# A change to a kernel

A Trainium2 kernel in raw Bass for eight cores. Each change is traced through the code before it is run; then its result is given, and at the end why.

## The inputs

From the reference program:

~~~python
D_MODEL = 1024
BATCH = 2
SEQ = 16384
DEPTH = 2
DEC_BATCH = 8
DEC_SEQ = 16
PAST_LEN = 1024
CHUNK = 64
WINDOW = 128
N_WIN_CHUNKS = WINDOW // CHUNK
HEAD_DIM = 64
N_Q_HEADS = 8
N_KV_HEADS = 2
GROUP = N_Q_HEADS // N_KV_HEADS
ATTN_WIDTH = N_Q_HEADS * HEAD_DIM
KV_WIDTH = N_KV_HEADS * HEAD_DIM
POOL_WINDOWS = (2, 4, 8, 16)
N_POOL_GROUPS = 4
POOL_WIDTH = 512
POOL_GROUP_DIM = POOL_WIDTH // N_POOL_GROUPS
POOL_MAXW = max(POOL_WINDOWS)
POOL_HIST = POOL_MAXW - 1
N_BRANCHES = 2
IN_WIDTH = ATTN_WIDTH + 2 * KV_WIDTH + POOL_WIDTH + N_BRANCHES * D_MODEL
D_FF = 2816
CONV_WIDTH = 3
CONV_HIST = CONV_WIDTH - 1
EPS = 1e-6
NEG_INF = -1e30
kernel_name = "hybrid_streaming_swa_pool_convffn_step"
def setup_inputs(seed: int = 0) -> dict:
    key = jax.random.key(seed)
    ks = jax.random.split(key, 24)
    def nrm(k, shape, scale):
        return jax.random.normal(k, shape, jnp.float32) * scale
    return {
        'x_prompt': nrm(ks[0], (BATCH, SEQ, D_MODEL), 1.0),
        'x_sample': nrm(ks[1], (DEC_BATCH, DEC_SEQ, D_MODEL), 1.0),
        'cache_k': nrm(ks[2], (DEPTH, DEC_BATCH, WINDOW, N_KV_HEADS, HEAD_DIM), 1.0),
        'cache_v': nrm(ks[3], (DEPTH, DEC_BATCH, WINDOW, N_KV_HEADS, HEAD_DIM), 1.0),
        'state_pool': nrm(ks[4], (DEPTH, DEC_BATCH, POOL_HIST, POOL_WIDTH), 1.0),
        'state_conv': nrm(ks[5], (DEPTH, DEC_BATCH, CONV_HIST, 2 * D_FF), 1.0),
        'norm_mix': 1.0 + nrm(ks[6], (DEPTH, D_MODEL), 0.05),
        'w_in': nrm(ks[7], (DEPTH, D_MODEL, IN_WIDTH), D_MODEL ** -0.5),
        'q_norm': 1.0 + nrm(ks[8], (DEPTH, HEAD_DIM), 0.05),
        'k_norm': 1.0 + nrm(ks[9], (DEPTH, HEAD_DIM), 0.05),
        'sinks': nrm(ks[10], (DEPTH, N_Q_HEADS), 1.0),
        'w_pool': nrm(ks[11], (DEPTH, N_POOL_GROUPS, POOL_GROUP_DIM, POOL_GROUP_DIM), POOL_GROUP_DIM ** -0.5),
        'pool_scale': 1.0 + nrm(ks[12], (DEPTH, POOL_WIDTH), 0.05),
        'w_br_attn': nrm(ks[13], (DEPTH, ATTN_WIDTH, D_MODEL), ATTN_WIDTH ** -0.5),
        'w_br_pool': nrm(ks[14], (DEPTH, POOL_WIDTH, D_MODEL), POOL_WIDTH ** -0.5),
        'gate_bias': nrm(ks[15], (DEPTH, N_BRANCHES, D_MODEL), 0.01),
        'w_out': nrm(ks[16], (DEPTH, D_MODEL, D_MODEL), D_MODEL ** -0.5),
        'norm_ffn': 1.0 + nrm(ks[17], (DEPTH, D_MODEL), 0.05),
        'w_up': nrm(ks[18], (DEPTH, D_MODEL, 2 * D_FF), D_MODEL ** -0.5),
        'conv_w': nrm(ks[19], (DEPTH, CONV_WIDTH, 2 * D_FF), CONV_WIDTH ** -0.5),
        'conv_b': nrm(ks[20], (DEPTH, 2 * D_FF), 0.01),
        'w_down': nrm(ks[21], (DEPTH, D_FF, D_MODEL), D_FF ** -0.5),
    }
~~~

## The kernel

This version passes the check below. Parts that the changes do not touch are left out, as marked.

~~~python
from contextlib import ExitStack
import numpy as np
import concourse.bass as bass
import concourse.mybir as mybir
from concourse.bass_utils import run_bass_kernel_spmd
F32 = mybir.dt.float32
BF16 = mybir.dt.bfloat16
ACTF = mybir.ActivationFunctionType
ALU = mybir.AluOpType
NCORES = 8
D = 1024
KT = 8
OWN = 4096
HALO = 384
TS = 16
TP = HALO + OWN
TT = TP + TS
EPS = 1e-6
DFF = 2816
NCH = 44
NJ = 22
PVL = 222
NXS = 4
NFG = 9
FW = 480
N0 = HALO + TS
NE = 194 + TS
MIX_UNITS = [("kv", 2048), ("q", 4096), ("pin", 4096), ("eg0", 4096), ("eg1", 4096), ("eg2", 4096), ("eg3", 4096),
             ("bra", 4096), ("brp", 4096), ("out0", 4096), ("out1", 4096)]
FFN_UNITS = [(f"up{f}", 4096) for f in range(11)] + [(f"dn{u}", 4096 if u < 5 else 2048) for u in range(6)]
UNITS = MIX_UNITS + FFN_UNITS
SIZE = dict(UNITS)
NU = len(UNITS)
UIDX = {n: i for i, (n, _) in enumerate(UNITS)}
OFF_G = [0, 8]
OFF_GB = 16
OFF_PS = 32
OFF_CW = [36, 80, 124]
OFF_CB = 168
OFF_GQ = 212
OFF_GK = 213
OFF_SK = 214
class Banks:
    def __init__(self, n=8):
        self.n = n
        self.clock = 0
        self.rel = {b: b - n for b in range(n)}
        self.busy = set()
        self.old = {}
    def get(self):
        b = min((b for b in range(self.n) if b not in self.busy), key=lambda x: self.rel[x])
        self.busy.add(b)
        return b
    def pair(self):
        c = [b for b in range(0, self.n, 2) if b not in self.busy and b + 1 not in self.busy]
        if not c:
            c = [b for b in range(self.n - 1) if b not in self.busy and b + 1 not in self.busy]
        b = min(c, key=lambda x: max(self.rel[x], self.rel[x + 1]))
        self.busy |= {b, b + 1}
        return b
    def put(self, *bs):
        for b in bs:
            self.clock += 1
            self.busy.discard(b)
            self.rel[b] = self.clock
# ... lines 66 to 75 left out
    g.l, g.i, g.k, g.own, g.last, g.par = l, 0, f"{l}m0", False, False, 0
# ... lines 77 to 87 left out
        g.l, g.i, g.k, g.own, g.last, g.par = l, i, f"{l}m{i}", True, i == 8, i % 2
# ... lines 89 to 108 left out
        g.last = i == NFG - 1
# ... lines 110 to 122 left out
class Slots:
    def __init__(self):
        self.n = 0
        self.ends = {}
    def take(self, ended_by, slot=None):
        if slot is None:
            slot = self.n % NXS
            self.n += 1
        prev = self.ends.get(slot)
        self.ends[slot] = (f"xs{slot}", ended_by) if ended_by[0] == "st" else ("dve_xn", ended_by)
        return slot, prev
def order_of_work(mg, fg, nm):
    sl = Slots()
    out = []
    add = out.append
    ncast = [0]
    def cast():
        if ncast[0] < len(CASTS):
            add(("cast", ncast[0]))
            ncast[0] += 1
    def load(J, p, slot=None):
        J.slot[p], prev = sl.take((J.k, 2 * p + 1), slot)
        add(("load", J, p, prev))
    def rload(g, p, slot=None):
        g.slot[p], prev = sl.take(("st", g.k, p), slot)
        add(("rload", g, p, prev))
    def loads(J):
        for p in range(4):
            load(J, p)
    def scales(J):
        add(("root", J))
        for p in range(4):
            add(("scale", J, p))
    def projections(G, pooled=True):
        vs = [("v", G, t) for t in list(range(len(G.tiles))) + (["s"] if G.samp else [])]
        def p(j):
            return [("pin", G, j), ("win", G, j)] if pooled else []
        def d(j):
            return [("dT", G, j)] if pooled else []
        def q(c):
            return [("qk", G, c), ("sq", G, c)]
        return [q("k") + ([] if pooled else vs), p(3) + q(0) + [("rms", G, "k")], p(2) + q(1) + [("rms", G, 0)], p(1) + q(2) + [("rms", G, 1)] + d(3),
                q(3) + [("rms", G, 2)] + p(0), (vs[:2] if pooled else []) + [("rms", G, 3)] + (vs[2:] if pooled else []), d(2) + d(1) + d(0)
                + ([("pins", G)] if G.samp else []) + [("state", G)]]
    def att(G):
        n = len(G.att)
        steps = [[] for _ in range(2 * n + 1)]
        for a in range(n):
            steps[2 * a].append(("S", G, a))
            steps[2 * a + 1].append(("PV", G, a))
            steps[2 * a + 2].insert(0, ("T", G, a))
        return steps
    def att_close(*Gs):
        A = [(G, a) for G in Gs for a in range(len(G.att))]
        steps = []
        for i in range(len(A) + 2):
            steps.append(([("T",) + A[i - 2]] if 0 <= i - 2 < len(A) else []) + ([("PV",) + A[i - 1]] if 0 <= i - 1 < len(A) else [])
                         + ([("S",) + A[i]] if i < len(A) else []))
        return steps
    def att_wide(*Gs):
        A = [(G, a) for G in Gs for a in range(len(G.att))]
        steps = [[] for _ in range(2 * len(A) + 2)]
        for i, t in enumerate(A):
            steps[2 * i].append(("S",) + t)
            steps[2 * i + 2].insert(0, ("PV",) + t)
            steps[2 * i + 3].append(("T",) + t)
        return steps
    def mixer(l, i, steps):
        G, last = mg[l][i], i == 8
        job = nm[l, "f", 0] if last else nm[l, "m", i + 2] if 1 <= i <= 6 else None
        steps = list(steps)
        if last:
            for n in ("up0", "up1", "up2"):
                add(("wload", l, n))
        if job is not None:
            loads(job)
        for m in range(KT):
            add(("E", G, m))
            if steps:
                out.extend(steps.pop(0))
            if m in (1, 3, 5) and 1 <= i <= 7:
                cast()
            if job is not None:
                if 1 <= m <= 4:
                    add(("stat", job, m - 1))
                if m == 5:
                    add(("fold2", job))
                if m == 6:
                    add(("fold3", job))
            if last and m in (1, 3, 5):
                add(("wload", l, f"up{(m + 5) // 2}"))
                add(("wload", l, f"up{(m + 11) // 2}"))
        if last:
            add(("wload", l, "up9"))
            add(("wload", l, "up10"))
        if job is not None:
            scales(job)
        for p in range(4):
            rload(G, p)
        add(("F", G, 0, 0))
        while steps:
            out.extend(steps.pop(0))
        add(("F", G, 0, 1))
        for c in range(4):
            add(("Fx", G, c))
        add(("F", G, 1, 0))
        for c in range(4, 8):
            add(("Fx", G, c))
    def ffn_up(l, g, mid):
        for j in range(NJ):
            add(("up", g, j, 0))
            add(("up", g, j, 1))
            if j > 0:
                add(("gelu", g, j - 1))
            mid(j)
        add(("gelu", g, NJ - 1))
        if g.last or g.samp:
            add(("cstate", g))
    def ffn_down(l, g, job):
        add(("dn", g, 0, 0, 16))
        if job is not None:
            scales(job)
        for c in range(1, 4):
            add(("dn", g, c, 0, 16))
# ... lines 247 to 256 left out
    def head():
        G0, G1, G2 = mg[0][0:3]
        n0, n1, n2 = (nm[0, "m", i] for i in range(3))
        for p in range(4):
            add(("x2k", n0, p))
        scales(n0)
        add(("xe", G0))
        for p in range(4):
            add(("x2k", n1, p))
        out.extend([("qk", G0, "k"), ("root", n1), ("sq", G0, "k"), ("scale", n1, 0)])
        out.extend([("v", G0, t) for t in (0, 1, 2, "s")])
        out.extend([("scale", n1, 1), ("scale", n1, 2), ("rms", G0, "k")])
        for p in range(4):
            load(n2, p)
        for c in range(4):
            out.extend([("qk", G0, c), ("sq", G0, c)] + ([("rms", G0, c - 1)] if c else []))
        out.extend([("scale", n1, 3), ("qk", G1, "k"), ("sq", G1, "k"), ("rms", G0, 3), ("v", G1, 0), ("v", G1, 1), ("rms", G1, "k"),
                    ("v", G1, 2), ("v", G1, 3), ("wpt", 0)])
        steps = att_wide(G0)
        def piece(*stages):
            out.extend(stages)
            if steps:
                out.extend(steps.pop(0))
        piece(("qk", G1, 0), ("sq", G1, 0))
        piece(("pin", G0, 3), ("win", G0, 3), ("pin", G0, 2), ("win", G0, 2))
        out.extend([("rms", G1, 0)])
        piece(("qk", G1, 1), ("sq", G1, 1))
        add(("dT", G0, 3))
        piece(("pin", G0, 1), ("win", G0, 1), ("pin", G0, 0), ("win", G0, 0))
        out.extend([("rms", G1, 1), ("dT", G0, 2)])
        piece(("qk", G1, 2), ("sq", G1, 2))
        add(("stat", n2, 0))
        piece(("pin", G1, 3))
        out.extend([("rms", G1, 2), ("dT", G0, 1), ("stat", n2, 1)])
        piece(("qk", G1, 3), ("sq", G1, 3))
        out.extend([("dT", G0, 0), ("stat", n2, 2)])
        piece(("pin", G1, 2))
        out.extend([("rms", G1, 3), ("stat", n2, 3), ("fold2", n2)])
        piece(("pin", G1, 1))
        add(("fold3", n2))
        scales(n2)
        for j in (3, 2, 1):
            add(("win", G1, j))
        piece(("qk", G2, "k"), ("sq", G2, "k"))
        piece(("v", G2, 0), ("v", G2, 1), ("rms", G2, "k"), ("v", G2, 2), ("v", G2, 3))
        add(("dT", G1, 3))
        out.extend([("pins", G0), ("state", G0)])
        steps += [[]] * (2 - len(steps)) + att_wide(G1)
        piece(("qk", G2, 0), ("sq", G2, 0))
        piece(("pin", G1, 0), ("win", G1, 0))
        out.extend([("rms", G2, 0), ("dT", G1, 2)])
        piece(("qk", G2, 1), ("sq", G2, 1))
        add(("dT", G1, 1))
        piece(("pin", G2, 3), ("win", G2, 3))
        add(("rms", G2, 1))
        piece(("qk", G2, 2), ("sq", G2, 2))
        add(("dT", G1, 0))
        piece(("pin", G2, 2), ("win", G2, 2))
        add(("rms", G2, 2))
        piece(("qk", G2, 3), ("sq", G2, 3))
        piece(("pin", G2, 1), ("win", G2, 1))
        add(("rms", G2, 3))
        for f in range(4):
            add(("fold", 0, f))
        out.extend([("dT", G2, 3), ("pin", G2, 0), ("win", G2, 0)])
        steps += [[]] * (3 - len(steps))
        for j in (2, 1, 0):
            steps[2 - j] = steps[2 - j] + [("dT", G2, j)]
        return steps
    def change():
        g = fg[0][8]
        G0, G1, G2 = mg[1][0:3]
        n0, n1, n2 = (nm[1, "m", i] for i in range(3))
        def mid(j):
            if j == 0:
                loads(n1)
            if 1 <= j <= 4:
                add(("stat", n1, j - 1))
            if j == 6:
                add(("fold2", n1))
            if j == 7:
                add(("fold3", n1))
            if j == 8:
                scales(n1)
            if j == 10:
                loads(n0)
            if j in (11, 13, 15, 17):
                add(("stat", n0, (j - 11) // 2))
            if j == 18:
                add(("fold2", n0))
            if j == 19:
                add(("fold3", n0))
            if j in (3, 5, 7):
                add(("wload", 1, {3: "kv", 5: "q", 7: "pin"}[j]))
            if j == 13:
                add(("exp", 1))
        ffn_up(0, g, mid)
        add(("tables", 1))
        scales(n0)
        load(n2, 0, 4)
        load(n2, 1, 5)
# ... lines 358 to 375 left out
        steps = att_close(G0, G1)
        for c in range(4, 8):
# ... lines 378 to 384 left out
            if c == 6:
                add(("fold3", n2))
                out.extend([("win", G1, 3), ("win", G1, 2), ("win", G1, 1)])
            add(("dn", g, c, 11, NJ))
        for c in range(4, 8):
            add(("dnx", g, c))
        scales(n2)
        for n in ("eg0", "brp", "bra", "eg1", "out0", "eg2", "eg3", "out1"):
            add(("wload", 1, n))
        add(("dT", G1, 3))
        *parts, rest = projections(G2)
        for p in parts:
            if p[0][0:2] == ("pin", G2):
                if p[0][2] == 3:
                    out.extend([("dT", G1, 2), ("pin", G1, 0), ("win", G1, 0)])
                if p[0][2] == 2:
                    add(("dT", G1, 1))
                if p[0][2] == 1:
                    add(("dT", G1, 0))
            out.extend(p)
            if steps:
                out.extend(steps.pop(0))
        while steps:
            out.extend(steps.pop(0))
        for f in range(4):
            add(("fold", 1, f))
        out.extend(rest)
    for l in range(2):
        begun = head() if l == 0 else []
        for i in range(9):
            steps = begun if i == 0 else att(mg[l][i + 1]) if i < 8 else []
            mixer(l, i, steps)
            if 1 <= i <= 6:
                for p in projections(mg[l][i + 2]):
                    out.extend(p)
        add(("corr", l))
        for g in fg[l]:
            if l == 0 and g.last:
                change()
                continue
            job = None if g.last else nm[l, "f", g.i + 1]
            def mid(j):
                if g.i == 0 and j % 2 == 0 and j >= 10:
                    add(("wload", l, f"dn{j // 2 - 5}"))
                if l == 0 and g.i > 0 and j in (2, 6, 10):
                    cast()
                if job is not None:
                    if j == 9:
                        loads(job)
                    if j in (11, 13, 15, 17):
                        add(("stat", job, (j - 11) // 2))
                    if j == 18:
                        add(("fold2", job))
                    if j == 20:
                        add(("fold3", job))
            ffn_up(l, g, mid)
            ffn_down(l, g, job)
    return out
CASTS = [(0, n) for n, _ in FFN_UNITS] + [(1, n) for n, _ in UNITS]
BASE = 16512
END = 229344
def build(marks, final):
    nc = bass.Bass("TRN2", target_bir_lowering=False)
    def din(name, shape, dt=F32):
        return nc.dram_tensor(name, list(shape), dt, kind="ExternalInput").ap()
    def dout(name, shape, dt=F32):
        return nc.dram_tensor(name, list(shape), dt, kind="ExternalOutput").ap()
# ... lines 452 to 456 left out
    expA_d = din("expA", [128, 8, 128])
    expB_d = din("expB", [128, 8, 128])
# ... lines 459 to 476 left out
    xm = [nc.dram_tensor(f"xm{l}", [KT, 128, TT], F32, kind="Internal").ap() for l in range(2)]
    x1 = nc.dram_tensor("x1", [KT, 128, TT], F32, kind="Internal").ap()
    wb = nc.dram_tensor("wb", [2 * NU, 128, 4096], BF16, kind="Internal").ap()
    with ExitStack() as es:
        off = {}
        def tile(name, shape, dt, at_):
            n = (int(np.prod(shape[1:])) * (4 if dt == F32 else 2) + 31) // 32 * 32
            off[name] = (at_, at_ + n)
            assert at_ + n <= END, name
            return nc.alloc_sbuf_tensor_at(name, list(shape), dt, offset=at_)
        top = [BASE]
        def sb(name, shape, dt):
            t = tile(name, shape, dt, top[0])
            top[0] = off[name][1]
            return t
# ... lines 492 to 512 left out
        def mixw(n):
            wt[n] = sb("w_" + n, [128, SIZE[n]], BF16)
# ... lines 515 to 520 left out
        expAB = [sb(f"exp{i}", [128, 8, 128], F32) for i in range(2)]
        PT = [sb(f"PT{i}", [128, 2, 1024], BF16) for i in range(2)]
        pinb = [sb(f"pinb{i}", [128, 528], F32) for i in range(3)]
        win = [sb(f"win{i}", [128, 528], F32) for i in range(2)]
# ... lines 525 to 555 left out
        dT0 = sb("dT0", [128, 4, 512], BF16)
        qT = sb("qT", [128, 4, 512], BF16)
        mixw("out1")
        mixT = sb("mixT", [128, KT, 512], BF16)
        M = off["mixT"][0]
        onesf = tile("onesf", [128, 128], F32, off["aT0"][0])
        srt = [tile(f"srt{i}", [128, 512], F32, off[f"tg0{i}"][0]) for i in range(2)]
        sq = [tile(f"sq{i}", [128, 512], BF16, off[f"tg1{i}"][0]) for i in range(2)]
        wraw = tile("wraw", [128, 512], F32, off["atok0"][0])
        xst = [tile("xst0", [128, KT, N0], F32, M + 8192 - KT * N0 * 4), tile("xst1", [128, KT, 512], F32, off["w_out0"][0])]
        mixE = tile("mixE", [128, KT, NE], BF16, M)
        xE = tile("xE", [128, KT, NE], BF16, M + 8192 - 2 * KT * NE)
        q1 = [tile("q1a", [128, 4, 512], BF16, off["w_out1"][0]), tile("q1b", [128, 4, 384], BF16, off["xE"][0] - 3072)]
        pq0 = tile("pq0", [128, 4, 16 + HALO - 190], F32, M - 4096)
        xs += [tile(f"xsl{4 + i}", [128, 2, 512], F32, off["w_eg0"][0] + 4096 * i) for i in range(2)]
        top[0] = U0
        for n, sz in FFN_UNITS[:11]:
            wt[n] = sb("w_" + n, [128, sz], BF16)
        ug = [sb(f"ug{i}", [128, FW], F32) for i in range(3)]
        uv = [sb(f"uv{i}", [128, FW], F32) for i in range(3)]
        assert early <= top[0]
        for n, sz in FFN_UNITS[11:]:
            wt[n] = sb("w_" + n, [128, sz], BF16)
        actT = sb("actT", [128, NJ, FW], BF16)
        assert top[0] <= off["q1b"][0], (top[0], off["q1b"])
        psb = es.enter_context(nc.psum_tensor("psb", [128, 8, 512], F32))
        def pvc(l, o, n=1):
            return pv[:, l * PVL + o: l * PVL + o + n]
        def wv(n, k):
            return wt[n][:, 0:SIZE[n]].rearrange("p (k c) -> p k c", k=k)
        mg = [mixer_groups(l) for l in range(2)]
        fg = [ffn_groups(l) for l in range(2)]
        xn, aT, dT = [xn0, xn1], [aT0, aT1], [dT0, dT1]
        for l in range(2):
            for g in mg[l]:
# ... lines 591 to 593 left out
                g.X = g.eX = xn[b]
                g.off = g.qo = 0
                g.eA, g.eD, g.eM, g.q = aT[b], dT[b], mixT, qT
                if g.i == 0:
                    g.off = g.qo = g.C0
                    g.eX, g.eD, g.eM, g.q = xE, dE, mixE, qE
                    g.kx, g.vx = kg0, Vg0
                else:
# ... lines 602 to 619 left out
        nm = {}
        for l in range(2):
            for g in mg[l]:
                J = nm[l, "m", g.i] = Norm()
# ... lines 624 to 626 left out
            for g in fg[l]:
                J = nm[l, "f", g.i] = Norm()
# ... lines 629 to 636 left out
        AG = order_of_work(mg, fg, nm)
        dram = {"xT": xT, "x1": x1, "xm0": xm[0], "xm1": xm[1]}
        def stored_by(src, t, n):
            if src == "xT":
                return []
            gs, segs = (mg[int(src[2])], "rsegs") if src[1] == "m" else (fg[0], "osegs")
            return [g for g in gs for (a, b, u) in (g.rsegs if segs == "rsegs" else g.osegs) if u < t + n and t < u + b - a]
        def rows(x, p, t, n):
            return x[2 * p:2 * p + 2, :, t:t + n].rearrange("k p t -> p k t")
        sems, value, bank = {}, {}, {}
        def sem(name):
            if name not in sems:
                sems[name] = es.enter_context(nc.semaphore(name))
            return sems[name]
        def up(name, key, n=1):
            value[name] = value.get(name, 0) + n
            marks[name, key] = value[name]
            return sem(name), n
        def at(name, key):
            assert not final or (name, key) in marks, (name, key)
            return sem(name), marks.get((name, key), 0)
        sq_turn = {it[1:]: i for i, it in enumerate([it for it in AG if it[0] == "sq"])}
        sq_at = list(sq_turn)
        pin_turn = {it[1:]: i for i, it in enumerate([it for it in AG if it[0] == "pin"])}
        pin_at = list(pin_turn)
        pb_at = [x for x in pin_at if x[0] is not mg[0][0]]
        pb_turn = {x: i for i, x in enumerate(pb_at)}
        def pin_tile(G, j):
            return pq0[:, j, :] if G is mg[0][0] else pinb[pb_turn[G, j] % 3]
        att_turn = {it[1:]: i for i, it in enumerate([it for it in AG if it[0] == "S"])}
        mix_turn = {it[1:]: i for i, it in enumerate([it for it in AG if it[0] == "E"])}
        mix_at = list(mix_turn)
        G0_, GL = mg[0][0], mg[0][8]
        def span_of(G, c):
            return 0 if c == "k" else G.C0
        def flat(G):
            return G.i < 3
        PB = Banks()
        def pe(e):
            def take(key, *ended):
                b = PB.get()
                bank[key] = b
                old = PB.old.get(b)
                PB.old[b] = ended
                return b, old
            def sum_squares(J, kk):
                e.wait_ge(*at("dve_x2" if J.keep == 0 and kk % 2 else "act_x2", (J.k, kk)))
                e.matmul(out=psb[:, bank["n", J.k], J.A:J.B], lhsT=onesf[:, :], rhs=sqx[kk % 3][:, J.A:J.B],
                         start=kk == 0, stop=kk == 7).then_inc(*up("pe_x2", (J.k, kk)))
            e.wait_ge(*at("dve_const", 0))
            for it in AG:
                k, G = it[0], it[1]
                if k == "x2k":
# ... lines 690 to 694 left out
                    if J.keep == 0:
                        sum_squares(J, 2 * p)
                        sum_squares(J, 2 * p + 1)
                elif k == "root" and G.keep is None:
                    b, old = take(("n", G.k), "dve_xn", (G.k, 7))
                    if old:
# ... lines 701 to 706 left out
                elif k == "qk":
# ... lines 708 to 713 left out
                    if G.first and c == 0 and G.l == 0:
                        e.wait_ge(*at("w0_q_a", 0))
                        e.wait_ge(*at("w0_q_b", 0))
                    elif G.first and c in ("k", 0):
# ... lines 718 to 720 left out
                    X, O = (G.X, 0) if c == "k" else (G.eX, G.off)
# ... lines 722 to 776 left out
                elif k == "S":
                    a = it[2]
                    col, n, q0, nkc, kp, vp, kc, vc = G.att[a]
                    if a == 0:
                        e.wait_ge(*at("dve_qk", (G.k, 3)))
                    if nkc == TS:
                        e.wait_ge(*at("kcache", G.l))
                    for X, (kx, nk) in enumerate(((kp, 128), (kc, nkc))):
# ... lines 785 to 790 left out
                        for g in range(2):
                            ins = e.matmul(out=psb[0:nk, b + g, 0:4 * n].rearrange("p (h q) -> p h q", h=4),
                                           lhsT=kx[g * 64:(g + 1) * 64, 0:nk],
                                           rhs=G.q[g * 64:(g + 1) * 64, 0:4, col - G.qo:col - G.qo + n], start=True, stop=True)
                        ins.then_inc(*up("pe_s", (G.k, a, X)))
                        PB.put(b, b + 1)
                elif k == "PV":
# ... lines 798 to 806 left out
                    if a == 0:
                        e.wait_ge(*at("dve_v", (G.k, "s" if G.samp else len(G.tiles) - 1)))
                        if G.i < 2:
                            e.wait_ge(*at("pool_ones", G.l))
# ... lines 811 to 848 left out
                elif k == "E":
# ... lines 850 to 867 left out
                    for a in (1, 0):
# ... lines 869 to 879 left out
                        if m == 0 and a == 0:
                            e.wait_ge(*at("dve_aT", (G.k, len(G.att) - 1)))
                            if G.i == 0:
                                e.wait_ge(*at(f"w{G.l}_bra", G.l))
# ... lines 884 to 946 left out
        def act(e):
# ... lines 948 to 954 left out
            for it in AG:
# ... lines 956 to 967 left out
                elif k == "stat":
# ... lines 969 to 973 left out
                    e.wait_ge(*at(f"xs{s}", ("ld", J.k, p)))
                    if J.zero is not None:
                        e.wait_ge(*at("pool_zero", (J.k, p)))
                    for h in range(2):
# ... lines 978 to 981 left out
                        e.activation(out=sqx[b][:, J.A:J.B], in_=xs[s][:, h, J.A:J.B],
                                     func=ACTF.Square).then_inc(*up("act_x2", (J.k, kk)))
                elif k == "fold2":
                    e.wait_ge(*at(f"{G.adds}_x2s", (G.k, 7)))
                    for h in range(2):
                        e.activation(out=sqx[1][64 - h * 64:128 - h * 64, G.A:G.B], in_=sqx[0][h * 64:64 + h * 64, G.A:G.B],
                                     func=ACTF.Copy).then_inc(*up("act_fold", (G.k, h)))
                elif k == "fold3":
                    e.wait_ge(*at(f"{G.adds}_hl", (G.k, "sub")))
                    e.activation(out=nhl[0:64, 0, G.A:G.B], in_=nhl[0:64, 1, G.A:G.B],
                                 func=ACTF.Copy).then_inc(*up("act_hl", G.k))
                elif k == "root":
                    o = psb[:, bank["n", G.k], G.A:G.B]
                    if G.keep is None:
                        e.wait_ge(*at("pe_norm", G.k))
                    else:
                        e.wait_ge(*at("pe_x2", (G.k, 7)))
                    e.activation(out=o, in_=o, func=ACTF.Ln, bias=epst[:, 0:1], scale=1.0).then_inc(*up("act_nl", G.k))
                    e.wait_ge(*at("act_nl", G.k))
                    e.activation(out=o, in_=o, func=ACTF.Exp, scale=-0.5).then_inc(*up("act_root", G.k))
                elif k == "sq":
                    c = it[2]
                    a, n = span_of(G, c), sq_turn[G, c]
                    if c == "k" and G.i >= 3:
                        e.wait_ge(*at("dve_mix", (mg[G.l][G.i - 2].k, 7)))
                    if G.l == 1 and G.first and c == "k":
                        e.wait_ge(*at("pool_mul", ("0f8", NJ - 3)))
                        e.wait_ge(*at("dve_mul", ("0f8", NJ - 1)))
                    if n >= 2:
                        e.wait_ge(*at("pe_rms", (sq_at[n - 2][0].k, sq_at[n - 2][1])))
                    e.wait_ge(*at("pe_qk", (G.k, c)))
                    e.activation(out=sq[n % 2][:, a:G.N], in_=psb[:, bank["qk", G.k, c], a:G.N],
                                 func=ACTF.Square).then_inc(*up("act_sq", (G.k, c)))
                elif k == "rms":
                    c = it[2]
                    a, n = span_of(G, c), sq_turn[G, c]
                    if n >= 2:
                        e.wait_ge(*at("dve_qk", (sq_at[n - 2][0].k, sq_at[n - 2][1])))
                    e.wait_ge(*at("pe_rms", (G.k, c)))
                    r = srt[n % 2][:, a:G.N]
                    e.activation(out=r, in_=psb[:, bank["rms", G.k, c], a:G.N], func=ACTF.Ln, bias=epst[:, 0:1],
                                 scale=1.0).then_inc(*up("act_ln", (G.k, c)))
                    e.wait_ge(*at("act_ln", (G.k, c)))
                    e.activation(out=r, in_=r, func=ACTF.Exp, scale=-0.5).then_inc(*up("act_rt", (G.k, c)))
                elif k == "pin":
                    j = it[2]
                    pb, b = pin_tile(G, j), bank["pin", G.k, j]
                    if pb_turn.get((G, j), 0) >= 3:
                        P, pj = pb_at[pb_turn[G, j] - 3]
# ... lines 1031 to 1046 left out
                elif k == "S":
                    a = it[2]
                    n, nkc = G.att[a][1], G.att[a][3]
                    for X, nk in ((0, 128), (1, nkc)):
                        b = bank["s", G.k, a, X]
                        o = psb[0:nk, b:b + 2, 0:4 * n]
                        e.wait_ge(*at("pe_s", (G.k, a, X)))
                        e.activation(out=o, in_=o, func=ACTF.Exp, scale=0.125).then_inc(*up("act_exp", (G.k, a, X)))
                elif k == "fold":
                    l, f = it[1:]
                    e.wait_ge(*at("pe_fold", (l, f, 1)))
                    e.activation(out=wv("brp", 4)[:, f, 0:512], in_=psb[:, bank["fo", l, f, 0], :],
                                 func=ACTF.Copy).then_inc(*up("act_br", (l, f)))
                elif k == "E":
                    m = it[2]
                    n = mix_turn[G, m]
                    if n == 0:
                        e.wait_ge(*at("dve_hgb", 0))
                    if m == 0 and G.i + 1 < 9:
                        e.wait_ge(*at("dve_qk", (mg[G.l][max(2, G.i + 1)].k, 3)))
                    if n >= 2:
                        P, pm = mix_at[n - 2]
                        e.wait_ge(*at("dve_mix", (P.k, pm)))
                    for a in range(2):
                        e.wait_ge(*at("pe_gate", (G.k, m, a)))
                        c = G.l * 16 + a * 8 + m
                        e.activation(out=tg[a][n % 2][:, G.C0:G.N], in_=psb[:, bank["g", G.k, m, a], G.C0:G.N], func=ACTF.Tanh,
                                     bias=hgb[:, c:c + 1], scale=0.5).then_inc(*up("act_tanh", (G.k, m, a)))
                elif k == "up":
                    j, h = it[2:]
                    b = bank["up", G.k, j, h]
                    n = (G.l * NFG + G.i) * NJ + j
# ... lines 1079 to 1082 left out
                    e.activation(out=(uv if h else ug)[n % 3][:, 0:G.NN], in_=psb[:, b, 2:G.NP], func=ACTF.Identity,
                                 bias=pvc(G.l, OFF_CB + c), scale=pvc(G.l, OFF_CW[2] + c)).then_inc(*up("act_ev", (G.k, j, h)))
                    if G.last or G.samp:
                        if j == 0 and h == 0 and G.l == 1:
                            e.wait_ge(*at("st_hs" if G.samp else "st_hp", 0))
                        o, lo = (hpo, G.n) if G.last else (hso, G.NP - 2)
                        e.activation(out=o[:, c, :], in_=psb[:, b, lo:lo + 2], func=ACTF.Copy).then_inc(*up("act_st", (G.k, j, h)))
                elif k == "gelu":
# ... lines 1091 to 1096 left out
                elif k == "wload":
# ... lines 1098 to 1110 left out
                    elif n in ("kv", "q", "pin"):
                        e.wait_ge(*at("pe_up", ("0f8", {"kv": 1, "q": 3, "pin": 5}[n], 1)))
                    elif n == "eg0":
                        e.wait_ge(*at("dve_xn", (mg[1][2].k, 3)))
# ... lines 1115 to 1128 left out
        def add_squares(e, J, p):
            for h in range(2):
                kk = 2 * p + h
                if kk == 0:
                    continue
                e.wait_ge(*at("act_x2", (J.k, kk)))
                if kk > 1:
                    e.wait_ge(*at(f"{J.adds}_x2s", (J.k, kk - 1)))
                e.tensor_tensor(out=sqx[0][:, J.A:J.B], in0=sqx[0][:, J.A:J.B], in1=sqx[1 + kk % 2][:, J.A:J.B],
                                op=ALU.add).then_inc(*up(f"{J.adds}_x2s", (J.k, kk)))
        def halves_of_sum(e, J):
            A, B = J.A, J.B
            e.wait_ge(*at("act_fold", (J.k, 1)))
            e.tensor_tensor(out=sqx[0][:, A:B], in0=sqx[0][:, A:B], in1=sqx[1][:, A:B],
                            op=ALU.add).then_inc(*up(f"{J.adds}_hl", (J.k, "sum")))
            if J in norm_before:
                e.wait_ge(*at("pe_norm", norm_before[J].k))
            e.wait_ge(*at(f"{J.adds}_hl", (J.k, "sum")))
            e.tensor_copy(out=nhl[:, 1, A:B], in_=sqx[0][:, A:B]).then_inc(*up(f"{J.adds}_hl", (J.k, "high")))
            e.wait_ge(*at(f"{J.adds}_hl", (J.k, "high")))
            e.tensor_tensor(out=nhl[:, 0, A:B], in0=sqx[0][:, A:B], in1=nhl[:, 1, A:B],
                            op=ALU.subtract).then_inc(*up(f"{J.adds}_hl", (J.k, "sub")))
        def dve(e):
# ... lines 1152 to 1159 left out
            for it in AG:
# ... lines 1161 to 1190 left out
                elif k == "xe":
                    e.wait_ge(*at("dve_xn", (G.k, 7)))
                    e.tensor_copy(out=xE[:, :, 0:G.N - G.C0], in_=G.X[:, :, G.C0:G.N]).then_inc(*up("dve_xe", G.k))
                elif k == "rms":
                    c = it[2]
                    r, b = srt[sq_turn[G, c] % 2], bank["qk", G.k, c]
                    if c == "k" and G.i >= 3:
                        P = mg[G.l][G.i - 1]
                        e.wait_ge(*at("pe_s", (P.k, len(P.att) - 1, 1)))
                    if c == "k" and G.l == 1 and (G.samp or G.last):
                        e.wait_ge(*at("st_kn" if G.samp else "st_kp", 0))
# ... lines 1202 to 1208 left out
                    for (lo, hi, dst) in to:
                        ins = e.scalar_tensor_tensor(out=dst, in0=psb[:, b, lo:hi], scalar=pvc(G.l, OFF_GK if c == "k" else OFF_GQ),
                                                     in1=r[:, lo:hi], op0=ALU.mult, op1=ALU.mult)
                    ins.then_inc(*up("dve_qk", (G.k, c)))
                elif k == "v":
                    t = it[2]
                    n = TS if t == "s" else 128
                    src = psb[0:n, bank["v", G.k, t], 0:128]
                    if t == 0 and G.i >= 3:
                        P = mg[G.l][G.i - 1]
                        e.wait_ge(*at("pe_pv", (P.k, len(P.att) - 1)))
                    if t == "s" or (G.last and t == 3):
                        if (G.l, t) != (0, "s"):
# ... lines 1222 to 1293 left out
                elif k == "PV":
                    a = it[2]
                    n, pi, b = G.att[a][1], att_turn[G, a] % 2, bank["pv", G.k, a]
                    O = psb[0:n, b:b + 2, 0:260].rearrange("p g (h e) -> p g h e", h=4)
# ... lines 1298 to 1309 left out
                elif k == "T":
# ... lines 1311 to 1313 left out
                    e.wait_ge(*at("pe_t", (G.k, a)))
                    e.tensor_copy(out=G.eA[:, :, col - G.off:col - G.off + n], in_=o[:, 0:4, 0:n]).then_inc(*up("dve_aT", (G.k, a)))
                elif k == "fold":
                    l, f = it[1:]
# ... lines 1318 to 1342 left out
                elif k == "up":
# ... lines 1344 to 1346 left out
                    b = bank["up", G.k, j, h]
                    e.wait_ge(*at("act_st" if G.last or G.samp else "act_ev", (G.k, j, h)))
                    e.scalar_tensor_tensor(out=u, in0=psb[:, b, 1:1 + G.NN], scalar=pvc(G.l, OFF_CW[1] + c), in1=u,
                                           op0=ALU.mult, op1=ALU.add).then_inc(*up("dve_tap1", (G.k, j, h)))
# ... lines 1351 to 1384 left out
        for (G, j) in pin_at:
            win_first[G, j] = 1 - z
            z = win_last[G, j] = (1 - z + j) % 2
        def first_load(e, n, parts=1):
            h = SIZE[n] // parts
            for i in range(parts):
                e.dma_start(out=wt[n][:, i * h:(i + 1) * h], in_=wun[UIDX[n], :, i * h:(i + 1) * h]).then_inc(*up(f"w0_{n}_{'ab'[i]}" if parts > 1 else "w0_" + n, 0, 16))
        def pool(e):
# ... lines 1393 to 1410 left out
            for it in AG:
# ... lines 1412 to 1421 left out
                elif k == "win":
# ... lines 1423 to 1425 left out
                    if G.own:
                        P = mg[G.l][G.i - 1]
# ... lines 1428 to 1435 left out
                    for s in range(j + 1):
# ... lines 1437 to 1443 left out
                        if s == 0 and i > 0:
                            Q, qj = pin_at[i - 1]
                            e.wait_ge(*at("pool_win", (Q.k, qj, qj)))
                        if s > 0:
                            e.wait_ge(*at("pool_win", (G.k, j, s - 1)))
                        e.tensor_tensor(out=win[z][:, lo:16 + n], in0=cur[:, lo:16 + n], in1=cur[:, lo - d:16 + n - d],
                                        op=ALU.add).then_inc(*up("pool_win", (G.k, j, s)))
                        cur, z = win[z], 1 - z
                    if G.l == 1 and G.i == 0 and j == 3:
                        e.wait_ge(*at("st_ph", 0))
                    e.tensor_copy(out=phist[:, j, :], in_=pb[:, n:n + 16]).then_inc(*up("pool_ph", (G.k, j)))
                elif k == "E" and G.l == 0 and G.i == 0 and it[2] == 0:
                    e.wait_ge(*at("pe_s", (mg[0][1].k, len(mg[0][1].att) - 1, 1)))
                    e.wait_ge(*at("dve_dT", (G.k, 0)))
                    first_load(e, "out1")
                elif k == "cast":
                    n = it[1]
                    l, u = CASTS[n]
                    i = l * NU + UIDX[u]
                    if n >= 4:
                        e.wait_ge(*at(f"cast{n % 4}", CASTS[n - 4]))
                    e.dma_start(out=wb[i, :, 0:SIZE[u]], in_=wun[i, :, 0:SIZE[u]]).then_inc(*up(f"cast{n % 4}", (l, u), 16))
                elif k == "corr":
                    l = it[1]
                    w0, w1, hs = pvc(l, OFF_CW[0], NCH), pvc(l, OFF_CW[1], NCH), hists[l]
# ... lines 1469 to 1502 left out
        def sp(e):
            e.dma_start(out=pv[:, 0:PVL], in_=pvec[:, 0:PVL]).then_inc(*up("c_pv", 0, 16))
            e.dma_start(out=xst[0][:, 0:2, :], in_=x0p[0]).then_inc(*up("xst0_0", 0, 16))
            e.dma_start(out=xst[0][:, 4:6, :], in_=x0p[2]).then_inc(*up("xst0_2", 0, 16))
            e.dma_start(out=hvt[:], in_=hv_d).then_inc(*up("c_hv", 0, 16))
            e.dma_start(out=xst[1][:, 0:2, :], in_=rows(xT, 0, HALO, 512)).then_inc(*up("xst1_0", 0, 16))
            e.dma_start(out=xst[1][:, 4:6, :], in_=rows(xT, 2, HALO, 512)).then_inc(*up("xst1_2", 0, 16))
            e.wait_ge(*at("c_pv", 0))
            e.dma_start(out=pv[:, PVL:], in_=pvec[:, PVL:]).then_inc(*up("c_pv", 1, 16))
            e.dma_start(out=invc[:], in_=invc_d).then_inc(*up("c_invc", 0, 16))
            e.dma_start(out=wraw[:], in_=wpt_d[0]).then_inc(*up("c_wpt", 0, 16))
            e.dma_start(out=sph[0][:], in_=sph_d[0]).then_inc(*up("c_sph", 0, 16))
            e.wait_ge(*at("c_sph", 0))
            e.dma_start(out=sph[1][:], in_=sph_d[1]).then_inc(*up("c_sph", 1, 16))
            for it in AG:
                k, G = it[0], it[1]
                if k == "load":
                    J, p, prev = it[1:]
                    s = J.slot[p]
                    if J.k == "0m2" and p == 0:
                        e.wait_ge(*at("w0_q_a", 0))
                        for i, d in enumerate((expA_d, expB_d)):
                            e.dma_start(out=expAB[i][:], in_=d).then_inc(*up(f"exp{i}", 0, 16))
                    if prev:
                        e.wait_ge(*at(*prev))
                    if s >= NXS and p == 0:
                        e.wait_ge(*at("pe_up", ("0f8", NJ - 1, 1)))
                        e.wait_ge(*at("pool_mul", ("0f8", NJ - 3)))
                        e.wait_ge(*at("dve_mul", ("0f8", NJ - 1)))
                    for (a, b, t) in J.segs:
                        for g in stored_by(J.src, t, b - a):
                            e.wait_ge(*at(f"xs{g.slot[p]}", ("st", g.k, p)))
                        e.dma_start(out=xs[s][:, :, a:b], in_=rows(dram[J.src], p, t, b - a)).then_inc(*up(f"xs{s}", ("ld", J.k, p), 16))
                elif k == "rload":
                    g, p, prev = it[1:]
# ... lines 1538 to 1551 left out
                elif k == "dnx":
                    m = it[2]
                    p, h = m // 2, m % 2
                    s = G.slot[p]
                    if G.l == 1 and G.last:
                        if h == 0:
                            e.wait_ge(*at("dve_dn", (G.k, m)))
# ... lines 1559 to 1565 left out
                elif k == "state":
                    if G.samp:
                        e.wait_ge(*at("dve_qk", (G.k, "k")))
                        e.dma_start(out=kTs_o[G.l], in_=kn32s[:, :]).then_inc(*up("st_kn", G.l, 16))
                        e.wait_ge(*at("dve_pss", G.k))
                        e.dma_start(out=ps_o[G.l], in_=pss[:, :, :]).then_inc(*up("st_pss", G.l, 16))
                    if G.last:
                        e.wait_ge(*at("dve_qk", (G.k, "k")))
                        e.dma_start(out=kTo_o[G.l], in_=kn32p[:, :]).then_inc(*up("st_kp", G.l, 16))
                        e.wait_ge(*at("pool_ph", (G.k, 0)))
# ... lines 1576 to 1595 left out
                elif k == "exp":
                    e.wait_ge(*at("pe_up", ("0f8", 11, 1)))
                    for i, d in enumerate((expA_d, expB_d)):
                        e.dma_start(out=expAB[i][:], in_=d).then_inc(*up(f"exp{i}", 1, 16))
                elif k == "tables":
                    e.wait_ge(*at("pe_up", ("0f8", NJ - 1, 1)))
# ... lines 1602 to 1611 left out
def build_nc():
    marks = {}
    build(marks, False)
    return build(marks, True)
def _fm(a, k):
    C = a.shape[1]
    return np.ascontiguousarray(a.reshape(k, 128, C).transpose(1, 0, 2)).reshape(128, k * C)
def _pack_units(w_in, w_br_attn, w_br_pool, w_out, w_up, w_down):
    out = np.zeros((2 * NU, 128, 4096), np.float32)
    def put(l, n, a):
        out[l * NU + UIDX[n], :, 0:a.shape[1]] = a
# ... lines 1623 to 1677 left out
_NC_CACHE = {}
def kernel(x_prompt, x_sample, cache_k, cache_v, state_pool, state_conv,
# ... lines 1680 to 1687 left out
    B = x_prompt.shape[0]
# ... lines 1689 to 1713 left out
    R = res.results
# ... lines 1715 to 1722 left out
    def kfix(a):
        return np.ascontiguousarray(a.transpose(0, 2, 1)).reshape(2, a.shape[2], 2, 64)
    def pfix(a):
        return np.ascontiguousarray(a[:, :, :, 1:16].transpose(0, 3, 2, 1)).reshape(2, 15, 512)
    def cfix(a):
        return np.ascontiguousarray(a.transpose(0, 3, 2, 1)).reshape(2, 2, NCH * 128)
# ... lines 1729 to 1741 left out
~~~

## The check

Each version is built for the chip and then run in the instruction-level simulator with its race detector on. The run must end, and the outputs must be finite and agree with the reference within bounds. A version can fail by a data race, a semaphore race, a deadlock, NaN or inf, wrong values, a read of memory that it has not written, or a refusal by the build. The simulator fills memory that was never written with NaN and refuses most reads of bytes that still belong to an earlier tile. The race detector takes semaphore waits and drains, with what follows from them, as order. Queue order serves between TensorE's matmuls and transposes, except in the row-tile case below; on another engine it does not order a compute instruction's write after an earlier compute instruction's read, whatever the distance. It also counts as data races, when nothing orders them, two engines on one PSUM bank and 32-partition quadrant, reads included; two matmuls from different row tiles of one tiling mode into one bank and quadrant; and two Pool instructions in which different Q7 cores both read or both write the same 16 partitions, the cores being counted from each operand's start partition. A wait on an engine's compute instruction covers its earlier compute instructions. Most reads of SBUF or PSUM bytes last written under another tensor's name are refused, padding included.

## Change 1, to the kernel above

~~~diff
--- before.py
+++ after.py
@@ -189,7 +189,7 @@
         return steps
     def mixer(l, i, steps):
         G, last = mg[l][i], i == 8
-        job = nm[l, "f", 0] if last else nm[l, "m", i + 2] if 1 <= i <= 6 else None
+        job = nm[l, "f", 0] if last else nm[l, "m", i + 2] if l <= i <= 6 else None
         steps = list(steps)
         if last:
             for n in ("up0", "up1", "up2"):
@@ -266,8 +266,6 @@
         out.extend([("qk", G0, "k"), ("root", n1), ("sq", G0, "k"), ("scale", n1, 0)])
         out.extend([("v", G0, t) for t in (0, 1, 2, "s")])
         out.extend([("scale", n1, 1), ("scale", n1, 2), ("rms", G0, "k")])
-        for p in range(4):
-            load(n2, p)
         for c in range(4):
             out.extend([("qk", G0, c), ("sq", G0, c)] + ([("rms", G0, c - 1)] if c else []))
         out.extend([("scale", n1, 3), ("qk", G1, "k"), ("sq", G1, "k"), ("rms", G0, 3), ("v", G1, 0), ("v", G1, 1), ("rms", G1, "k"),
@@ -279,49 +277,27 @@
                 out.extend(steps.pop(0))
         piece(("qk", G1, 0), ("sq", G1, 0))
         piece(("pin", G0, 3), ("win", G0, 3), ("pin", G0, 2), ("win", G0, 2))
-        out.extend([("rms", G1, 0)])
+        add(("rms", G1, 0))
         piece(("qk", G1, 1), ("sq", G1, 1))
         add(("dT", G0, 3))
         piece(("pin", G0, 1), ("win", G0, 1), ("pin", G0, 0), ("win", G0, 0))
         out.extend([("rms", G1, 1), ("dT", G0, 2)])
         piece(("qk", G1, 2), ("sq", G1, 2))
-        add(("stat", n2, 0))
-        piece(("pin", G1, 3))
-        out.extend([("rms", G1, 2), ("dT", G0, 1), ("stat", n2, 1)])
+        add(("dT", G0, 1))
+        piece(("pin", G1, 3), ("win", G1, 3))
+        out.extend([("rms", G1, 2), ("dT", G0, 0)])
         piece(("qk", G1, 3), ("sq", G1, 3))
-        out.extend([("dT", G0, 0), ("stat", n2, 2)])
-        piece(("pin", G1, 2))
-        out.extend([("rms", G1, 3), ("stat", n2, 3), ("fold2", n2)])
-        piece(("pin", G1, 1))
-        add(("fold3", n2))
-        scales(n2)
-        for j in (3, 2, 1):
-            add(("win", G1, j))
-        piece(("qk", G2, "k"), ("sq", G2, "k"))
-        piece(("v", G2, 0), ("v", G2, 1), ("rms", G2, "k"), ("v", G2, 2), ("v", G2, 3))
-        add(("dT", G1, 3))
-        out.extend([("pins", G0), ("state", G0)])
-        steps += [[]] * (2 - len(steps)) + att_wide(G1)
-        piece(("qk", G2, 0), ("sq", G2, 0))
-        piece(("pin", G1, 0), ("win", G1, 0))
-        out.extend([("rms", G2, 0), ("dT", G1, 2)])
-        piece(("qk", G2, 1), ("sq", G2, 1))
-        add(("dT", G1, 1))
-        piece(("pin", G2, 3), ("win", G2, 3))
-        add(("rms", G2, 1))
-        piece(("qk", G2, 2), ("sq", G2, 2))
-        add(("dT", G1, 0))
-        piece(("pin", G2, 2), ("win", G2, 2))
-        add(("rms", G2, 2))
-        piece(("qk", G2, 3), ("sq", G2, 3))
-        piece(("pin", G2, 1), ("win", G2, 1))
-        add(("rms", G2, 3))
+        piece(("pin", G1, 2), ("win", G1, 2))
+        out.extend([("rms", G1, 3), ("pins", G0), ("state", G0), ("dT", G1, 3)])
+        steps = att_wide(G1)
+        piece(("pin", G1, 1), ("win", G1, 1))
+        add(("pin", G1, 0))
         for f in range(4):
             add(("fold", 0, f))
-        out.extend([("dT", G2, 3), ("pin", G2, 0), ("win", G2, 0)])
-        steps += [[]] * (3 - len(steps))
+        add(("win", G1, 0))
+        steps = steps[1:]
         for j in (2, 1, 0):
-            steps[2 - j] = steps[2 - j] + [("dT", G2, j)]
+            steps[6 - 2 * j] = steps[6 - 2 * j] + [("dT", G1, j)]
         return steps
     def change():
         g = fg[0][8]
@@ -414,7 +390,7 @@
         for i in range(9):
             steps = begun if i == 0 else att(mg[l][i + 1]) if i < 8 else []
             mixer(l, i, steps)
-            if 1 <= i <= 6:
+            if l <= i <= 6:
                 for p in projections(mg[l][i + 2]):
                     out.extend(p)
         add(("corr", l))
@@ -565,7 +541,7 @@
         xst = [tile("xst0", [128, KT, N0], F32, M + 8192 - KT * N0 * 4), tile("xst1", [128, KT, 512], F32, off["w_out0"][0])]
         mixE = tile("mixE", [128, KT, NE], BF16, M)
         xE = tile("xE", [128, KT, NE], BF16, M + 8192 - 2 * KT * NE)
-        q1 = [tile("q1a", [128, 4, 512], BF16, off["w_out1"][0]), tile("q1b", [128, 4, 384], BF16, off["xE"][0] - 3072)]
+        q1 = [qT, tile("q1b", [128, 4, 384], BF16, off["xE"][0] - 3072)]
         pq0 = tile("pq0", [128, 4, 16 + HALO - 190], F32, M - 4096)
         xs += [tile(f"xsl{4 + i}", [128, 2, 512], F32, off["w_eg0"][0] + 4096 * i) for i in range(2)]
         top[0] = U0
@@ -1514,15 +1490,16 @@
             e.dma_start(out=sph[0][:], in_=sph_d[0]).then_inc(*up("c_sph", 0, 16))
             e.wait_ge(*at("c_sph", 0))
             e.dma_start(out=sph[1][:], in_=sph_d[1]).then_inc(*up("c_sph", 1, 16))
+            e.wait_ge(*at("w0_q_a", 0))
+            for i, d in enumerate((expA_d, expB_d)):
+                e.dma_start(out=expAB[i][:], in_=d).then_inc(*up(f"exp{i}", 0, 16))
             for it in AG:
                 k, G = it[0], it[1]
                 if k == "load":
                     J, p, prev = it[1:]
                     s = J.slot[p]
                     if J.k == "0m2" and p == 0:
-                        e.wait_ge(*at("w0_q_a", 0))
-                        for i, d in enumerate((expA_d, expB_d)):
-                            e.dma_start(out=expAB[i][:], in_=d).then_inc(*up(f"exp{i}", 0, 16))
+                        e.wait_ge(*at("w0_eg0", 0))
                     if prev:
                         e.wait_ge(*at(*prev))
                     if s >= NXS and p == 0:
~~~

### Trace

1. The diff, hunk by hunk.
- `mixer`: the job condition goes from `1 <= i <= 6` to `l <= i <= 6`. Layer 0, mixer 0 now also carries `nm[0,"m",2]` (n2): loads into `xs` slots, `stat`, `fold2`, `fold3`, `scales`.
- `head`, first part: the four `load(n2, p)` go.
- `head`, second part: n2's stats, folds and scales go, with every G2 stage (`qk`, `sq`, `rms`, `v`, `pin`, `win`, `dT`). The G1 pool stages and `att_wide(G1)` steps are re-dealt, and the returned steps carry `dT` of G1.
- Main loop: `projections(mg[l][i + 2])` runs for `l <= i <= 6`, so G2 of layer 0 is projected after mixer 0.
- `q1[0]` becomes `qT` instead of a tile over `w_out1`.
- `sp`: the `expAB` DMAs move ahead of the loop. The first n2 load waits for `w0_eg0`.

2. Order of layer 0 after the change. `head()` emits G0's and G1's `qk/sq/rms`, and nothing for G2. Then `mixer(0, 0, begun)` emits the loads, `("E", G0, 0)`, ..., `("E", G0, 7)`, n2's scales, the F items. Only then does the loop emit `projections(mg[0][2])`, which holds `("rms", G2, "k")`, `("rms", G2, 0)`, ..., `("rms", G2, 3)`. For layer 1 the condition is `1 <= i`, as before, and `change` still treats G2 itself.

3. Indices of the steps. `att_wide(G)` makes 2n+2 lists. Index 1 is empty: S sits at even indices, PV from index 2 at even ones, T from 3. So `steps = steps[1:]`, after one pop, drops an empty list. With n = 4 for G1, ten lists less two leave eight, and `6 - 2 * j` gives 2, 4, 6, all in range. For G0, eight `piece` calls precede `steps = att_wide(G1)`; n = 3 gives exactly eight lists, with the last T at index 7. The length of `att` is set in left-out lines; the forecast does not rest on it.

4. `q1[0] = qT`: can G2's q writes overtake G1's S reads? The lines that assign `q1` to groups are left out; take G1 of layer 0 as its user and G2 on the default `qT`. DVE writes `qT` in `rms` of G2, and its `pe_s` wait is only for `G.i >= 3`. DVE's item T of G1's last step comes earlier in the list, since mixer 0 empties its steps before `("F", G, 0, 1)`. That item holds `e.wait_ge(*at("pe_t", (G.k, a)))`, a TensorE instruction issued after the last S of G1, and a wait covers the earlier ones. That question is settled by the `pe_t` wait.

5. `sq` and `srt` lie on `tg1`/`tg0`: which lines keep the two uses apart, now that G2's `sq` follows E of G0 rather than preceding it? In one direction, ACT's `sq` of G2 must follow the DVE reads of `tg` in E(G0, 7). The printed wait `dve_mix` is for `G.i >= 3`, so it does not apply to G2. ACT does wait for `pe_qk` of G2, and TensorE's `qk` follows the F items of G0 in its queue; F's waits are in left-out lines. This direction stays with those lines.

6. The other direction is guarded in ACT's E branch, printed and not in the diff:
`if m == 0 and G.i + 1 < 9:`
`e.wait_ge(*at("dve_qk", (mg[G.l][max(2, G.i + 1)].k, 3)))`.
For G0, `G.i` is 0, so `max(2, 1)` is 2 and the key is `("0m2", 3)`: the last `rms` of G2. Before the change that `rms` was in `head`, ahead of E(G0, 0). Where is it now? By step 2, behind all of mixer 0.

7. Numbers. `dve_qk` rises by one per `rms` on DVE, five for each group (k, 0, 1, 2, 3). G0 gives 1 to 5, G1 gives 6 to 10, G2 gives 11 to 15 in either version. `marks` is filled from DVE's list order, so the key `("0m2", 3)` exists and is 15; the assertion in `at` passes. When ACT reaches E(G0, 0), only ten `rms` items stand before it, so `dve_qk` can reach 10 unless DVE can go on to G2's items.

8. Can DVE get there alone? DVE's list has E(G0, 0) to E(G0, 7) before `rms` of G2. Mixing uses the gates that ACT's tanh writes (`act_tanh`); that DVE branch is left out. A second path needs none of it: DVE's `rms` of G2 scales by `r = srt[...]`, which ACT writes in its own `rms` item, behind `e.wait_ge(*at("pe_rms", (G.k, c)))`; and `pe_rms` of G2 needs ACT's `sq` of G2. Both ACT items come after E(G0, 0) in ACT's list. The scales of n2 also need ACT's `root`, which is after E(G0, 0) too. ACT's queue is in order, so nothing behind the blocked wait issues.

9. The cycle: ACT holds at E(G0, 0) for `dve_qk >= 15`; the increments 11 to 15 need ACT's `sq` and `rms` of G2; these are queued behind E(G0, 0) on ACT. No other increment raises `dve_qk`. This is independent of timing. The Trainium skill's page on debugging hangs names an unsatisfiable set of semaphore waits as a usual cause at kernel level.

10. Remaining places. `exp` waits for `w0_q_a` on sp ahead of the loop; the DMA that posts it is issued from left-out lines, a name TensorE also waits on. `w0_eg0` is presumably posted by `first_load(e, "eg0")` in left-out pool lines. Pool's `first_load(e, "out1")` keeps its waits. None of these unties step 9. E(G0, 0) of layer 1 keeps its order, since `change` emits G2's projections before mixer 0.

11. Weighing. The stale `dve_qk` wait at E(G0, 0) stalls on every schedule, and early, before any output of layer 0 is stored. The possible hazards of step 5 lie behind that point and would never be reached. No build refusal shows in the printed lines. The forecast is that the run stops with ACT waiting for G2's `rms`, which ACT itself must feed: a deadlock.

Verdict before the run: it deadlocks (chance of passing: 3 in 100).

### Result

The version deadlocked.

~~~text
DeadlockException: Deadlock detected!
simulate(): machine quiescent with 5 timeline(s) still parked — deadlock:
  Core 0: DVE waits for ACT, ACT waits for DVE.
  Core 0: DVE is stuck at I-28315 (EventSemaphore, just before kernel.py:1304): act_tanh (Sem142) is 0 and must be >= 2. ACT I-21801 (Activation, kernel.py:1049) would add 1, but comes 2 instructions after I-21799, where ACT is stuck; 287 more instructions would add to it.
  Core 0: ACT is stuck at I-21799 (EventSemaphore, just before kernel.py:1049): dve_qk (Sem115) is 10 and must be >= 15. DVE I-28465 (TensorScalarPtr, kernel.py:1186) would add 1, but comes 150 instructions after I-28315, where DVE is stuck; 79 more instructions would add to it.
  Core 0: SP is stuck at I-38265 (EventSemaphore, just before kernel.py:1522): dve_xn (Sem105) is 16 and must be >= 18. DVE I-28436 (TensorScalarPtr, kernel.py:1160) would add 1, but comes 121 instructions after I-28315, where DVE is stuck; 271 more instructions would add to it.
  Core 0: PE is stuck at I-668 (EventSemaphore, just before kernel.py:768): act_tanh (Sem142) is 0 and must be >= 2. ACT I-21801 (Activation, kernel.py:1049) would add 1, but comes 2 instructions after I-21799, where ACT is stuck; 287 more instructions would add to it.
  Core 0: PL is stuck at I-35065 (EventSemaphore, just before kernel.py:1425): dve_dT (Sem138) is 5 and must be >= 6. DVE I-28363 (TensorScalarPtr, kernel.py:1221) would add 1, but comes 48 instructions after I-28315, where DVE is stuck; 66 more instructions would add to it.
~~~

## Trying a fix

Steps 6 to 9 found this fault. ACT's E wait, keyed by max(2, G.i + 1), needs dve_qk 15 and finds 10; DVE is parked for act_tanh 2 and finds 0. Mixer 0 of layer 0 must wait for G1. Step 5's reverse guard, G.i >= 3, has the same outdated bound.

~~~diff
--- before.py
+++ after.py
@@ -979,5 +979,5 @@
                     c = it[2]
                     a, n = span_of(G, c), sq_turn[G, c]
-                    if c == "k" and G.i >= 3:
+                    if c == "k" and G.i >= 2 + G.l:
                         e.wait_ge(*at("dve_mix", (mg[G.l][G.i - 2].k, 7)))
                     if G.l == 1 and G.first and c == "k":
@@ -1040,5 +1040,5 @@
                         e.wait_ge(*at("dve_hgb", 0))
                     if m == 0 and G.i + 1 < 9:
-                        e.wait_ge(*at("dve_qk", (mg[G.l][max(2, G.i + 1)].k, 3)))
+                        e.wait_ge(*at("dve_qk", (mg[G.l][max(G.l + 1, G.i + 1)].k, 3)))
                     if n >= 2:
                         P, pm = mix_at[n - 2]
~~~

E(G0, 0) of layer 0 now waits for dve_qk 10, already reached; layer 1 keeps its key of G2. G2's first sq waits for dve_mix of E(G0, 7), which comes earlier on DVE, so no new cycle arises. The risk lies in what the deadlock hid: the new use of qT and left-out guards written for G2 in the head. The reordered stages otherwise look consistent, so a pass is more likely than not. Chance of passing: 77 in 100.

The patched version deadlocked.

~~~text
DeadlockException: Deadlock detected!
simulate(): machine quiescent with 5 timeline(s) still parked — deadlock:
  Core 0: ACT waits for PL, PL waits for PE, PE waits for ACT.
  Core 0: ACT is stuck at I-21827 (EventSemaphore, just before kernel.py:958): pool_x2s (Sem206) is 0 and must be >= 1. PL I-35083 (TensorTensor, kernel.py:1113) would add 1, but comes 4 instructions after I-35079, where PL is stuck; 237 more instructions would add to it.
  Core 0: PL is stuck at I-35079 (EventSemaphore, just before kernel.py:1367): pe_s (Sem116) is 12 and must be >= 14. PE I-851 (Matmult, kernel.py:768) would add 1, but comes 27 instructions after I-824, where PE is stuck; 125 more instructions would add to it.
[cut]
~~~

### A second try, on top of the first

The first fault is gone; a second cycle that it hid now shows. ACT, in the stats of n2, needs pool_x2s 1. The adding Pool instruction stands behind the E(G0, 0) item, where Pool holds out1's load for pe_s 14: 6 for G0 plus 8 for G1. pe_s is 12, as G1's last S is dealt to m = 4, while ACT's stat for kk = 3 comes at m = 2 and PE waits for ACT; the message is cut there. Moving n2's stats into mixer 0 set this off. The Pool wait kept w_out1 whole while G1's q lay on it as q1a. With q1[0] = qT it protects nothing of G1. A repair can end that stale dependence; keying the wait to G0's last S keeps order for the head's other tenants, and dve_dT still covers DVE's reads of pq0.

~~~diff
--- before.py
+++ after.py
@@ -1430,5 +1430,5 @@
                     e.tensor_copy(out=phist[:, j, :], in_=pb[:, n:n + 16]).then_inc(*up("pool_ph", (G.k, j)))
                 elif k == "E" and G.l == 0 and G.i == 0 and it[2] == 0:
-                    e.wait_ge(*at("pe_s", (mg[0][1].k, len(mg[0][1].att) - 1, 1)))
+                    e.wait_ge(*at("pe_s", (mg[0][0].k, len(mg[0][0].att) - 1, 1)))
                     e.wait_ge(*at("dve_dT", (G.k, 0)))
                     first_load(e, "out1")
~~~

Pool now waits for pe_s 6, passed in the head, so it issues out1's load and reaches the additions for n2; ACT and then PE go on to G1's last S. The new risk is a tenant of w_out1 in left-out lines that G1 still reads. Of the printed tiles, pq0 and xst0 are finished by then. Later guards for G2's projections, still untested, are the larger doubt, yet the order looks sound. Chance of passing: 78 in 100.

The patched version passed the check.

The pass confirms that both cycles are gone; the patched version was not run on a chip. The last patch cures the second fault. It gives up nothing of the change, and the wait for G0's last S may be more than `w_out1` needs. That `q1a` held G1's q, that ACT's stat for kk = 3 waits for `pool_x2s` 1, and that `pe_s` 14 splits into 6 and 8 are inferences about left-out lines; that no other tile on `w_out1` still needs the old wait rests on the check. The move of n2's stats was not the whole trigger. With these counts, G1's last S was already in mixer 0 before the change, but at m = 0, ahead of every stat there; the diff also put it off to m = 4. The `dve_mix` hunk was not tested alone.

## Why change 1 failed

The rule for both faults: a wait blocks every later item of its own engine, so it must not name work that needs one of those items. It follows from each engine walking the one list `AG` in order, and both messages bear it out. Before the change `head` listed G2's `rms`, and also n2's stats and scales, ahead of `("E", G0, 0)`, so neither engine held such an item behind its wait.

The second fault lay in Pool's E item: its wait for G1's last S stood ahead of the additions for n2. The change brought n2's stats into mixer 0 and dealt that S behind the first of them. PE now needs ACT's gates before it reaches that S, while ACT needs Pool's sums. Curing ACT's wait alone therefore exposed a loop of three engines.

A chip would hang too; the Trainium skill's page on debugging hangs lists unsatisfiable semaphore waits as a cause.

The trace in hindsight. The forecast was right, by the reported cause. Steps 6 to 9 decided it.

Step 9, "No other increment raises `dve_qk`", is false: 2 layers of 9 groups give 90 increments, so 80 remain, 75 of them beyond G2's five. All lie behind the stall, so the cycle stands.

Step 10 saw that Pool's `first_load(e, "out1")` keeps its waits, but did not ask what stands behind them. That was a second deadlock, which the first one hid. Step 10 also guessed who posts `w0_eg0`; SP stuck on `dve_xn` shows that wait was met.

Step 11, "before any output of layer 0 is stored", is likely false: `("state", G0)` stands in `head`, ahead of SP's loads, and issues the `kTs_o` store if `G.samp`, which left-out lines set.

Step 5's doubt rested on left-out F waits. The patched version adds a `dve_mix` wait there; whether it was needed was not run.

To carry over. When a stage is moved in a shared work list, check every wait for another engine's work, those that name a stage by a fixed index, such as `max(2, G.i + 1)` or `mg[0][1].k`, first of all, and see whether any of the waiting engine's own items that feed the named stage, directly or through other engines, now stand behind the wait on its queue. After one cycle is cured, look for the next.
